# Two-layer trunk: linear recurrence, differential attention and convolutional gated MLP

A Trainium2 kernel in Tile, and a series of changes to it. Each change is traced through the code, then its result is given.

The kernel streams the weights of two layers through `raw` tiles by DMA and splits each into an F32R high part on ACT and a low remainder on DVE, which PE multiplies with activations split the same way. Each layer runs recurrent fronts, value projections, eight attention heads, an output projection and an MLP in two halves, and a closing norm writes the result. `blk` counts the weight blocks that PE has consumed; `steps` and `defer` queue functions by block number, and `run_due` emits them between matmuls, so issue order is fixed under `tc.manual_schedule()`. Wide accumulations use the two two-bank `ps_main` tiles, short ones the two one-bank `ps_t` slots, and most temporaries share the eight `t2` slots. The framework tracks reads and writes of every tile, adds the waits, and gives a slot to the next tile once all accesses to the former one are done.

## The inputs

The reference program's inputs, by name, type and shape:

~~~text
x: float32 [1, 256, 2048]
positions: int32 [1, 256]
attn_norm: float32 [2, 2048]
w_in: float32 [2, 2048, 5120]
lambda_q1: float32 [2, 64]
lambda_k1: float32 [2, 64]
lambda_q2: float32 [2, 64]
lambda_k2: float32 [2, 64]
subln: float32 [2, 128]
lru_conv_w: float32 [2, 4, 1024]
lru_conv_b: float32 [2, 1024]
gate_a_w: float32 [2, 8, 128, 128]
gate_a_b: float32 [2, 8, 128]
gate_x_w: float32 [2, 8, 128, 128]
gate_x_b: float32 [2, 8, 128]
lru_lambda: float32 [2, 1024]
lru_norm: float32 [2, 1024]
w_out: float32 [2, 2048, 2048]
mlp_norm: float32 [2, 2048]
w_up: float32 [2, 2048, 12288]
ffn_conv_w: float32 [2, 3, 12288]
ffn_conv_b: float32 [2, 12288]
w_down: float32 [2, 6144, 2048]
final_norm: float32 [2048]
~~~

## The kernel

This version passes the check below. Parts that the changes do not touch are left out, as marked.

~~~python
import math
from contextlib import ExitStack
import concourse.bass as bass
import concourse.tile as tile
from concourse import mybir
from concourse._compat import with_exitstack
F32 = mybir.dt.float32
F32R = mybir.dt.float32r
I32 = mybir.dt.int32
AF = mybir.ActivationFunctionType
ALU = mybir.AluOpType
AX = mybir.AxisListType
P = 128
D_MODEL = 2048
SEQ = 256
DEPTH = 2
HEADS = 8
QK_DIM = 64
V_DIM = 128
LRU = 1024
LT = LRU // P
D_FF = 6144
EPS = 1e-6
KD = D_MODEL // P
NPAIR = KD // 2
NPH = D_FF // P // 2
UB = 16
U_IN = 40
U_OUT = 16
U_UP = 96
U_DN = 48
U_LAYER = U_IN + U_OUT + U_UP + U_DN
C_LCW, C_LCB, C_GB, C_LAM, C_LN, C_LRU = 0, 32, 40, 56, 64, 72
C_AN, C_MN, C_SUB, C_FCW, C_FCB, C_LAYER = 72, 88, 104, 105, 393, 489
C_FN = DEPTH * C_LAYER
C_ALL = C_FN + 16
K_ID, K_MASK, K_INVF, K_SIGN, K_ALL = 0, 128, 256, 257, 258
LAM_INIT = [0.8 - 0.6 * math.exp(-0.3 * l) for l in range(DEPTH)]
TWO_PI = 2.0 * math.pi
# ... lines 40 to 42 left out
MAGIC = 12582912.0
TURNS = 4096.0
SB = 8
RUN = 16
HI_SHARE = 0.65
FIRST = 4
FINE = 2
LEAD = 4
FULL = (0, 1)
HI_LEAD = 5
LO_LEAD = 4
RAW_BUFS = 3
HI_BUFS = 7
LO_BUFS = 6
@with_exitstack
def trunk_kernel(ctx: ExitStack, tc: tile.TileContext, w, x, gains, pos, cst, kc, lamv, gw, out):
    nc = tc.nc
    pe, act, dve, pool, sync = nc.tensor, nc.scalar, nc.vector, nc.gpsimd, nc.sync
    const = ctx.enter_context(tc.tile_pool(name="const", bufs=1))
    rawp = ctx.enter_context(tc.tile_pool(name="raw", bufs=RAW_BUFS))
    hip = ctx.enter_context(tc.tile_pool(name="hi", bufs=HI_BUFS))
    lop = ctx.enter_context(tc.tile_pool(name="lo", bufs=LO_BUFS))
    xhp = ctx.enter_context(tc.tile_pool(name="xh", bufs=KD))
    actp = ctx.enter_context(tc.tile_pool(name="actp", bufs=24))
    t2 = ctx.enter_context(tc.tile_pool(name="t2", bufs=8))
    t1 = ctx.enter_context(tc.tile_pool(name="t1", bufs=3))
    rp = ctx.enter_context(tc.tile_pool(name="rp", bufs=1))
    sm = ctx.enter_context(tc.tile_pool(name="sm", bufs=16))
    ps_main = ctx.enter_context(tc.tile_pool(name="ps_main", bufs=2, space=bass.MemoryType.PSUM))
    ps_sc = ctx.enter_context(tc.tile_pool(name="ps_sc", bufs=1, space=bass.MemoryType.PSUM))
    ps_t = ctx.enter_context(tc.tile_pool(name="ps_t", bufs=2, space=bass.MemoryType.PSUM))
    def tmp2(name):
        return t2.tile([P, 2, SEQ + 3], F32, tag="t2", name=name)[:, :, 0:SEQ]
    def tmp1(name, n=SEQ):
        return t1.tile([P, SEQ], F32, tag="t1", name=name)[:, 0:n]
    def small(name, n):
        return sm.tile([P, 16], F32, tag="sm", name=name)[:, 0:n]
    gain_sb = const.tile([P, 2 * KD], F32, name="gain_sb")
    cst_sb = const.tile([P, C_ALL], F32, name="cst_sb")
    kc_sb = const.tile([P, K_ALL], F32, name="kc_sb")
    lam_sb = t2.tile([P, 2, SEQ + 3], F32, tag="t2", name="lam_sb").rearrange("p a b -> p (a b)")[
        :, 0:DEPTH * 4 * QK_DIM
    ]
    pos_sb = t1.tile([P, SEQ], I32, tag="t1", name="pos_sb")
    x_sb = [const.tile([P, 2, SEQ], F32, name=f"x{i}") for i in range(NPAIR)]
    trig_sb = const.tile([P, 2, SEQ], F32, name="trig_sb")
    ones = const.tile([P, 1], F32, name="ones")
    mones = const.tile([P, 1], F32, name="mones")
    mhalf = const.tile([P, 2], F32, name="mhalf")
    half_sb = const.tile([P, 1], F32, name="half_sb")
    hb_sb = const.tile([P, DEPTH, 2 * LT], F32, name="hb_sb")
    sp2_sb = const.tile([P, DEPTH, LT], F32, name="sp2_sb")
    decay_sb = const.tile([P, DEPTH, LT], F32, name="decay_sb")
    gsub_sb = const.tile([P, DEPTH], F32, name="gsub_sb")
    nlam_sb = const.tile([P, DEPTH], F32, name="nlam_sb")
    ident = kc_sb[:, K_ID:K_ID + P]
    def ccol(l, c, n=1):
        at = l * C_LRU + c if c < C_LRU else (DEPTH - 1) * C_LRU + l * (C_LAYER - C_LRU) + c
        return cst_sb[:, at:at + n]
    raw_t, hi_t, lo_t = {}, {}, {}
    half_unit = UB * P // 2
    PROJECTED = [(0, i) for i in range(NPAIR) if i not in FULL]
# ... lines 105 to 109 left out
    for l in range(DEPTH):
        b = l * U_LAYER
        if l == 0:
            for i in range(KD // 2):
                quarter, part = divmod(i, 2)
                cols = slice(part * half_unit, (part + 1) * half_unit)
                stream.append([(b + quarter, cols), (b + 16 + quarter, cols)])
            order = [4, 5, 20, *range(6, 16), 21, 22, 23]
        else:
            order = [*range(0, 8)]
            for quarter in range(4):
                order += [16 + quarter, 8 + 2 * quarter, 9 + 2 * quarter]
            order += [20, 21, 22, 23]
        order += [*range(24, U_IN)]
        for half, i in PROJECTED:
            order += [U_IN + 8 * h + i for h in ((0, 1) if half is None else (half,))]
        order += [*range(U_IN + U_OUT, U_LAYER)]
        stream += [[(b + i, slice(0, UB * P))] for i in order]
    n_units = len(stream)
    state = {"load": 0, "hi": 0, "lo": 0, "blk": 0, "at": 0, "seq": 0, "side": 0}
    def new_raw(v):
        raw_t[v] = rawp.tile([P, UB * P], F32, tag="raw", name=f"raw{v}")
        return raw_t[v]
    def load_to(u):
        while state["load"] <= min(u, n_units - 1):
            v = state["load"]
            raw, at = new_raw(v), 0
            for unit, cols in stream[v]:
                n = cols.stop - cols.start
                sync.dma_start(out=raw[:, at:at + n], in_=w[unit, :, cols])
                at += n
            state["load"] += 1
    n_split = n_units * UB // SB
    def raw_part(v):
        ru, part = divmod(v, UB // SB)
        return raw_t[ru][:, part * SB * P:(part + 1) * SB * P]
    def hi_to(u):
        while state["hi"] <= min(u, n_split - 1):
            v = state["hi"]
            hi_t[v] = hip.tile([P, SB * P], F32R, tag="hi", name=f"hi{v}")
            act.activation(out=hi_t[v], in_=raw_part(v), func=AF.Copy)
            state["hi"] += 1
    def lo_to(u):
        while state["lo"] <= min(u, n_split - 1):
            v = state["lo"]
            lo_t[v] = lop.tile([P, SB * P], F32R, tag="lo", name=f"lo{v}")
            dve.tensor_tensor(out=lo_t[v], in0=raw_part(v), in1=hi_t[v].bitcast(F32), op=ALU.subtract)
            if (v + 1) % (UB // SB) == 0:
                raw_t.pop(v // (UB // SB))
            state["lo"] += 1
    deferred = []
    def defer(n, fn):
        state["seq"] += 1
        deferred.append((state["blk"] + n, state["seq"], fn))
    def steps(*pairs):
        for n, fn in pairs:
            defer(n, fn)
    def run_due(everything=False):
        while True:
            due = [d for d in deferred if everything or d[0] <= state["blk"]]
            if not due:
                return
            d = min(due, key=lambda e: e[0])
            deferred.remove(d)
            d[2]()
    def passed(blocks):
        state["blk"] += blocks
    def next_blocks(n, timed=True):
        b = state["at"]
        u, s = divmod(b, SB)
        if s == 0:
            hi_t.pop(u - 1, None)
            lo_t.pop(u - 1, None)
            lo_to(u)
            hi_to(u + HI_LEAD)
        elif s == SB // 2:
            lo_to(u + LO_LEAD)
            load_to(state["lo"] // (UB // SB) + RAW_BUFS - 1)
        state["at"] += n
        if timed:
            run_due()
            passed(n)
        return hi_t[u][:, s * P:(s + n) * P], lo_t[u][:, s * P:(s + n) * P]
    def narrow_group(dst, table, keys):
        last = len(keys) - 1
        for i, key in enumerate(keys):
            wh, wl = next_blocks(1)
            o = table[key]
            pe.matmul(out=dst, lhsT=wh, rhs=o[:, 0], start=(i == 0), stop=False)
            pe.matmul(out=dst, lhsT=wh, rhs=o[:, 1], start=False, stop=False)
            pe.matmul(out=dst, lhsT=wl, rhs=o[:, 0], start=False, stop=(i == last))
    def wide_items(bank, table, keys, first=True, last=True):
        end = len(keys) - 1
        return [(bank, table, key, first and i == 0, last and i == end) for i, key in enumerate(keys)]
    def runs(items):
        for i in range(0, len(items), RUN):
            run(items[i:i + RUN])
    def run(items):
        sides = (0, 1) if state["side"] == 0 else (1, 0)
        state["side"] = sides[1]
        taken = []
        for side in sides:
            for i, (dst, table, key, first, last) in enumerate(items):
                if side == sides[0]:
                    taken.append(next_blocks(1, timed=False))
                run_due()
                if side == 0:
                    o = table[key].rearrange("p a b -> p (a b)")
                else:
                    dst, o = dst[:, 0:SEQ], table[key][:, 0]
                pe.matmul(
                    out=dst, lhsT=taken[i][side], rhs=o, start=first and side == sides[0],
                    stop=last and side == sides[1], skip_group_check=True,
                )
                passed(HI_SHARE if side == 0 else 1.0 - HI_SHARE)
    def evacuate(pb, dst, wait=0):
        def second_halves():
            act.activation(out=dst, in_=pb[:, :, SEQ:], func=AF.Copy)
        def first_halves():
            dve.tensor_tensor(out=dst, in0=pb[:, :, 0:SEQ], in1=dst, op=ALU.add)
        steps((wait + 1, second_halves), (wait + 4, first_halves))
    def single(name):
        return banks(name)[:, 0]
    def banks(name):
        return ps_main.tile([P, 2, 512], F32, tag="main", name=name)
    def tbank(name, n=512):
        return ps_t.tile([P, 512], F32, tag="t", name=name)[:, 0:n]
    xh = {}
    def split_high(pool_, tag, name, src, scale):
        t = pool_.tile([P, 2, SEQ], F32R, tag=tag, name=name)
        act.activation(out=t[:, 0], in_=src, func=AF.Copy, scale=scale)
        return t
    def split_low(t, src, scale):
        dve.scalar_tensor_tensor(
            out=t[:, 1], in0=src, scalar=scale, in1=t[:, 0].bitcast(F32), op0=ALU.mult, op1=ALU.subtract
        )
    class Sums:
        def __init__(self, name, width):
            self.name, self.width, self.n = name, width, 0
        def add(self, sq):
            if self.n == 0:
                self.acc = rp.tile([P, 2, SEQ], F32, tag="acc", name=f"acc_{self.name}", bufs=1)
                self.kept = sq
            elif self.n == 1:
                dve.tensor_tensor(out=self.acc, in0=self.kept, in1=sq, op=ALU.add)
                self.kept = None
            else:
                dve.tensor_tensor(out=self.acc, in0=self.acc, in1=sq, op=ALU.add)
            self.n += 1
        def fold(self):
            dve.tensor_tensor(out=self.acc[:, 0], in0=self.acc[:, 0], in1=self.acc[:, 1], op=ALU.add)
        def total(self):
            ps = tbank(f"ss_{self.name}", 2)
            for tb in range(2):
# ... lines 264 to 267 left out
        def column(self, sums):
# ... lines 269 to 273 left out
            self.col = rp.tile([P, 2], F32, tag=f"col_{self.name[0]}", name=f"col_{self.name}", bufs=2)
# ... lines 275 to 283 left out
        def to_row(self):
            pb = self.spread()
            self.row = rp.tile([P, SEQ], F32, tag=f"row_{self.name[0]}", name=f"row_{self.name}", bufs=1)
            act.activation(out=self.row, in_=pb, func=AF.Copy)
        def finish(self, start):
            steps((start, self.fold), (start + 8, self.total), (start + 17, self.to_row))
        def row2(self):
            return self.row.unsqueeze(1).to_broadcast([P, 2, SEQ])
    def setup_tables():
        n, f = tmp2("turns"), tmp2("rest")
        ang, many = tmp1("ang"), tmp1("many")
        def twice(t):
            return t.unsqueeze(1).to_broadcast([P, 2, SEQ])
        def angle():
            dve.tensor_copy(out=many, in_=pos_sb)
            dve.tensor_scalar(out=ang, in0=many, scalar1=kc_sb[:, K_INVF:K_INVF + 1], scalar2=None, op0=ALU.mult)
# ... lines 300 to 316 left out
        def reduced():
# ... lines 318 to 322 left out
            )
        def mirrored(side):
            pool.tensor_scalar(out=n, in0=f, scalar1=-1.0, scalar2=side * math.pi, op0=ALU.mult, op1=ALU.add)
        def folded(side):
            dve.tensor_tensor(out=f, in0=f, in1=n, op=ALU.min if side > 0 else ALU.max)
        def sines():
            act.activation(out=trig_sb, in_=f, func=AF.Sin)
        def signed():
            dve.tensor_scalar(
                out=trig_sb[:, 1], in0=trig_sb[:, 1], scalar1=kc_sb[:, K_SIGN:K_SIGN + 1], scalar2=None, op0=ALU.mult
            )
# ... lines 334 to 336 left out
        )
    def setup_decay():
        def both(c, n):
            return cst_sb[:, 0:DEPTH * C_LRU].rearrange("p (l c) -> p l c", l=DEPTH)[:, :, c:c + n]
        def vec(name):
            return small(name, DEPTH * LT).rearrange("p (l c) -> p l c", l=DEPTH)
        lam = both(C_LAM, LT)
        e, z, z2, q = (vec(name) for name in ("e", "z", "z2", "q"))
        def exps():
            act.activation(out=e, in_=lam, func=AF.Abs)
            act.activation(out=e, in_=e, func=AF.Exp, scale=-1.0)
# ... lines 348 to 364 left out
        steps((0, exps), (6, argument), (12, lambda: terms(8, 4)), (16, lambda: terms(4, 0)), (20, close))
    def setup_lambda():
        s = small("s", 2 * DEPTH)
        pairs = lam_sb.rearrange("p (m t b) -> p m t b", t=2, b=QK_DIM)
        def dots():
            pr = tmp2("pr")[:, 0].rearrange("p (m b) -> p m b", b=QK_DIM)
            dve.tensor_tensor(out=pr, in0=pairs[:, :, 0], in1=pairs[:, :, 1], op=ALU.mult)
            dve.reduce_sum(out=s, in_=pr, axis=AX.X)
        def exps():
            act.activation(out=s, in_=s, func=AF.Exp)
# ... lines 375 to 388 left out
    def lru_front(l, j):
        i = j % 2
        if i == 0:
            pair.clear()
            for name in ("gl", "th", "bx"):
                pair[name] = actp.tile([P, 2, SEQ], F32, tag="a", name=f"{name}{l}_{j}")
            pair["xc"] = tmp2(f"xc{l}_{j}")
        both = dict(pair)
        xc, gl = both["xc"][:, i], both["gl"][:, i]
        xg = t2.tile([P, 2, SEQ + 3], F32, tag="t2", name=f"xg{l}_{j}")
        xs, body = xg[:, 0], xg[:, :, 3:]
        cw = ccol(l, C_LCW + 4 * j, 4)
        pool.memset(xs[:, 0:3], 0.0)
        def scaled():
            dve.tensor_tensor(out=body, in0=body, in1=norms["n"].row2(), op=ALU.mult)
        def first_tap():
            act.activation(out=xc, in_=xs[:, 0:SEQ], func=AF.Identity, scale=cw[:, 0:1], bias=ccol(l, C_LCB + j))
            act.activation(out=gl, in_=body[:, 1], func=AF.Gelu_apprx_tanh)
        def taps():
            for t in range(1, 4):
                dve.scalar_tensor_tensor(
                    out=xc, in0=xs[:, t:t + SEQ], scalar=cw[:, t:t + 1], in1=xc, op0=ALU.mult, op1=ALU.add
                )
        def start(n=0):
            steps((n + 6, scaled), (n + 9, first_tap), (n + 13, taps))
            if i:
                lru_back(l, j - 1, both, n + 25)
        return body, start
    def lru_back(l, j0, both, n):
        gl, th, bx, xc = (both[name] for name in ("gl", "th", "bx", "xc"))
        y = bx
        tl = {}
        def gates():
            tl["gp"] = [tbank(f"gp{l}_{j0 + i}") for i in range(2)]
            for i in range(2):
                for g in range(2):
                    pe.matmul(
                        out=tl["gp"][i][:, g * SEQ:(g + 1) * SEQ], lhsT=gate_w[g * LT + j0 + i], rhs=xc[:, i],
                        start=True, stop=True,
                    )
            if j0 == LT - 2:
                gate_w.clear()
        def tanhs(i):
            j, gp, tr = j0 + i, tl["gp"][i], th[:, i]
            if i == 0:
                tl["ti"], tl["u"] = tmp2(f"ti{l}_{j0}"), tmp2(f"u{l}_{j0}")
            sp, rate = sp2_sb[:, l, j:j + 1], decay_sb[:, l, j:j + 1]
            act.activation(out=tr, in_=gp[:, 0:SEQ], func=AF.Tanh, scale=0.5, bias=hb_sb[:, l, j:j + 1])
            act.activation(
                out=tl["ti"][:, i], in_=gp[:, SEQ:], func=AF.Tanh, scale=0.5, bias=hb_sb[:, l, LT + j:LT + j + 1]
            )
            act.activation(out=tl["u"][:, i], in_=tr, func=AF.Exp, scale=rate, bias=rate)
            act.activation(out=tr, in_=tr, func=AF.Tanh, scale=sp, bias=sp)
        def guess():
            act.activation(out=tl["u"], in_=tl["u"], func=AF.Identity, scale=0.5, bias=half_sb)
        def gated():
            dve.scalar_tensor_tensor(out=bx, in0=tl["ti"], scalar=1.0, in1=xc, op0=ALU.add, op1=ALU.mult)
        def invert():
            t, u = tl["ti"], tl["u"]
            dve.scalar_tensor_tensor(out=t, in0=th, scalar=1.0, in1=u, op0=ALU.add, op1=ALU.mult)
            dve.scalar_tensor_tensor(out=u, in0=t, scalar=2.0, in1=u, op0=ALU.subtract, op1=ALU.mult)
        def root():
            tl["sq"] = tmp2(f"sq{l}_{j0}")
            act.activation(out=tl["sq"], in_=th, func=AF.Sqrt)
        def decay():
            act.activation(out=th, in_=tl["u"], func=AF.Identity, scale=-2.0, bias=mones)
        def force():
            sq = tl["sq"]
            dve.scalar_tensor_tensor(out=sq, in0=sq, scalar=-1.0, in1=tl["u"], op0=ALU.mult, op1=ALU.mult)
            dve.tensor_tensor(out=bx, in0=sq, in1=bx, op=ALU.mult)
# ... lines 459 to 463 left out
        def gate():
            dve.tensor_tensor(out=y, in0=tl["sq"], in1=gl, op=ALU.mult)
            lru_y[j0] = y
        def square():
            act.activation(out=gl, in_=y, func=AF.Square)
        def summed():
            lru_sums[l].add(gl)
            if j0 == LT - 2:
                lru_sums[l].finish(12)
                for p in range(0, LT, 2):
                    lru_split(l, p, 36 + 20 * p)
        steps(
            (n, gates), (n + 4, lambda: tanhs(0)), (n + 8, lambda: tanhs(1)), (n + 11, guess), (n + 12, root),
            (n + 19, gated), (n + 20, invert), (n + 24, decay), (n + 26, force), (n + 31, scans), (n + 34, gate),
            (n + 40, square), (n + 46, summed),
        )
    lru_y = {}
    def lru_split(l, j0, start):
        parts = {}
        def scaled():
            y = lru_y[j0]
            dve.tensor_tensor(out=y, in0=y, in1=lru_sums[l].row2(), op=ALU.mult)
        def high():
            for i in range(2):
                parts[i] = split_high(actp, "a", f"ml{l}_{j0 + i}", lru_y[j0][:, i], ccol(l, C_LN + j0 + i))
        def low():
            y = lru_y.pop(j0)
            for i in range(2):
                split_low(parts[i], y[:, i], ccol(l, C_LN + j0 + i))
                mixed[HEADS + j0 + i] = parts[i]
        steps((start, scaled), (start + 3, high), (start + 7, low))
    lru_sums = {}
    SEG = ((0, P), (P, 3 * P))
    vals = {}
    def attention(l, h, tabs):
# ... lines 499 to 507 left out
        def turns():
            dve.stream_shuffle(rot, qk, [(i + 16) % 32 for i in range(32)])
            dve.tensor_tensor(out=qk, in0=qk, in1=cr, op=ALU.mult)
        def rope():
            dve.tensor_tensor(out=rot, in0=rot, in1=sr, op=ALU.mult)
            dve.tensor_tensor(out=qk, in0=qk, in1=rot, op=ALU.add)
        def scores():
            s = tl["s"] = ps_sc.tile([P, 2, 512], F32, tag="sc", name=f"s{l}_{h}")
# ... lines 516 to 531 left out
        def exps():
            s = tl["s"]
            tl["p"] = [
                actp.tile([P, 4 * P], F32, tag="a", name=f"pr{l}_{h}_{c}")[:, 0:3 * P] for c in range(2)
# ... lines 536 to 547 left out
        def second():
            p1 = tl["p"][1]
            for qb, (a, b) in enumerate(SEG):
                act.activation(out=p1[:, a:b], in_=p1[:, a:b], func=AF.Copy, scale=tot[:, qb, 1:2])
# ... lines 552 to 563 left out
        def turned():
            tl["at"] = t2.tile([P, 4 * P + 6], F32, tag="t2", name=f"at_sb{l}_{h}")[:, 0:3 * P]
            act.activation(out=tl["at"], in_=tl["tb"], func=AF.Copy)
        def values():
            at, ob = tl["at"], tbank(f"ob{l}_{h}", 2 * P)
            g, c = divmod(h, 4)
            v = [vals[g, tb][:, c * P:(c + 1) * P] for tb in range(2)]
            pe.matmul(out=ob[:, 0:P], lhsT=at[:, 0:P], rhs=v[0], start=True, stop=True)
            pe.matmul(out=ob[:, P:], lhsT=at[:, P:2 * P], rhs=v[0], start=True, stop=False)
            pe.matmul(out=ob[:, P:], lhsT=at[:, 2 * P:], rhs=v[1], start=False, stop=True)
            tl["ob"] = ob
# ... lines 575 to 578 left out
        def mean():
            dve.tensor_scalar(out=ss, in0=ss, scalar1=1.0 / V_DIM, scalar2=EPS, op0=ALU.mult, op1=ALU.add)
            pool.tensor_tensor(out=rs, in0=ss, in1=mhalf, op=ALU.pow)
        def normed():
            for qb, r in enumerate(quarters):
                act.activation(out=tl["o"][:, r], in_=tl["ob"][:, r], func=AF.Copy, scale=rs[:, qb:qb + 1])
        def back():
            tb = tl["tb"] = tbank(f"ot{l}_{h}", SEQ)
            for qb, r in enumerate(quarters):
                pe.transpose(out=tb[:, r], in_=tl["o"][:, r], identity=ident)
        def high():
            tl["m"] = split_high(actp, "a", f"ma{l}_{h}", tl["tb"], gsub_sb[:, l:l + 1])
        def low():
            split_low(tl["m"], tl["tb"], gsub_sb[:, l:l + 1])
            mixed[h] = tl["m"]
        def start():
            if h == HEADS - 1:
                a, b, c = 19, 51, 83
            else:
                a, b, c = 22, 54, 98
            steps(
                (5, turns), (8, rope), (a, scores), (a + 3, maxima), (a + 10, exps), (a + 16, weights),
                (a + 19, second), (a + 22, difference), (b, turn), (b + 3, turned), (b + 12, values), (b + 15, squares),
                (b + 19, mean), (b + 24, normed), (c, back), (c + 3, high), (c + 7, low),
            )
        return qk, start
    hidden = {}
    def mlp_front(l, i):
        us = t2.tile([P, 2, SEQ + 3], F32, tag="t2", name=f"us{l}_{i}")
        pool.memset(us[:, :, 1:3], 0.0)
        body = us[:, :, 3:]
        def scaled(s=None, source=None):
            dst, row = (body, norms["m"].row2()) if s is None else (body[:, s], norms["m"].row)
            dve.tensor_tensor(out=dst, in0=dst if source is None else source, in1=row, op=ALU.mult)
        cc = tmp2(f"cc{l}_{i}")
        tiles = (i, 2 * NPH + i)
        t = actp.tile([P, 2, SEQ], F32R, tag="a", name=f"h{l}_{i}")
        def first_tap(s):
            act.activation(
                out=cc[:, s], in_=us[:, s, 1:SEQ + 1], func=AF.Identity, scale=ccol(l, C_FCW + 3 * tiles[s]),
                bias=ccol(l, C_FCB + tiles[s]),
            )
        def taps(s):
            for j in range(1, 3):
                dve.scalar_tensor_tensor(
                    out=cc[:, s], in0=us[:, s, j + 1:j + 1 + SEQ], scalar=ccol(l, C_FCW + 3 * tiles[s] + j),
                    in1=cc[:, s], op0=ALU.mult, op1=ALU.add,
                )
        def gelu():
            act.activation(out=cc[:, 0], in_=cc[:, 0], func=AF.Gelu_apprx_tanh)
        def close():
            dve.tensor_tensor(out=cc[:, 0], in0=cc[:, 0], in1=cc[:, 1], op=ALU.mult)
        def high():
            act.activation(out=t[:, 0], in_=cc[:, 0], func=AF.Copy)
        def low():
            dve.tensor_tensor(out=t[:, 1], in0=cc[:, 0], in1=t[:, 0].bitcast(F32), op=ALU.subtract)
            hidden[i] = t
        def start():
            steps(
                (5, scaled), (8, lambda: first_tap(0)), (8, lambda: first_tap(1)), (11, lambda: taps(0)),
                (12, lambda: taps(1)), (14, gelu), (18, close), (20, high), (23, low),
            )
        def by_halves(pair):
            one = pair(0)
            runs(wide_items(one, xh, features))
            steps(
                (1, lambda: act.activation(out=body[:, 0], in_=one[:, SEQ:], func=AF.Copy)),
                (3, lambda: dve.tensor_tensor(out=body[:, 0], in0=one[:, 0:SEQ], in1=body[:, 0], op=ALU.add)),
                (5, lambda: scaled(0)), (7, lambda: first_tap(0)), (9, lambda: taps(0)), (11, gelu),
            )
            two = pair(1)[:, 0:SEQ]
            narrow_group(two, xh, features)
            steps(
                (0, lambda: scaled(1, two)), (1, lambda: first_tap(1)), (3, lambda: taps(1)), (6, close),
                (8, high), (10, low),
            )
        return body, start, by_halves
    def next_operand(k, gain, tag):
        xk = x_sb[k // 2][:, k % 2]
        xh[k] = split_high(xhp, "xh", f"xh{tag}_{k}", xk, gain)
        split_low(xh[k], xk, gain)
    def square_pair(i, sums):
        sq = tmp2(f"xq_{sums.name}_{i}")
        act.activation(out=sq, in_=x_sb[i], func=AF.Square)
        sums.add(sq)
    norms = {}
    features = range(KD)
    def wide_pair(name, made):
        pb = banks(name)
        runs([item for s in range(2) for item in wide_items(pb[:, s], xh, features)])
        evacuate(pb, made[0])
        made[1]()
    def value_step(pv, k, wh, wl):
        for tb in range(2):
            run_due()
# ... lines 674 to 678 left out
    def value_banks(l, g):
        return ps_sc.tile([P, 2, 512], F32, tag="sc", name=f"pv{l}_{g}")
    def value_quarter(l, g, quarter, pv):
        for k in range(4 * quarter, 4 * quarter + 4):
            wh, wl = next_blocks(4, timed=False)
            value_step(pv, k, wh, wl)
        if quarter == 3:
            defer(4, lambda: values_out(l, g, pv))
    def values_out(l, g, pv):
        for tb in range(2):
            v = actp.tile([P, 512], F32, tag="a", name=f"v{l}_{g}_{tb}")
            act.activation(out=v, in_=pv[:, tb], func=AF.Copy, scale=norms["n"].col[:, tb:tb + 1])
            vals[g, tb] = v
    def first_stage():
# ... lines 693 to 698 left out
        def part(table, u, g, k):
            at = (k % 2) * 4 * P
            return table[2 * u + g][:, at:at + 4 * P]
        def prepare(k):
# ... lines 703 to 709 left out
            for g in range(2):
                v = 2 * u + g
                if k % 2 == 0:
                    hi_t[v] = hip.tile([P, SB * P], F32R, tag="hi", name=f"hi{v}")
                    lo_t[v] = lop.tile([P, SB * P], F32R, tag="lo", name=f"lo{v}")
# ... lines 715 to 719 left out
                )
        def recurrent(k, side):
            u = k // 2
            for s in range(4):
                run_due()
                dst = rb[s // 2][:, s % 2]
                if side == 0:
                    pe.matmul(
                        out=dst, lhsT=part(hi_t, u, 0, k)[:, s * P:(s + 1) * P], rhs=xh[k].rearrange("p a b -> p (a b)"),
                        start=(k == 0), stop=(k == KD - 1), skip_group_check=True,
                    )
                else:
                    pe.matmul(
                        out=dst[:, 0:SEQ], lhsT=part(lo_t, u, 0, k)[:, s * P:(s + 1) * P], rhs=xh[k][:, 0],
                        start=False, stop=False, skip_group_check=True,
                    )
                passed(HI_SHARE if side == 0 else 1.0 - HI_SHARE)
        def values(k):
            value_step(pv, k, part(hi_t, k // 2, 1, k), part(lo_t, k // 2, 1, k))
        for k in range(0, KD + LEAD, 2):
            if k < KD:
                prepare(k)
                prepare(k + 1)
                raw_t.pop(k // 2, None)
                square_pair(k // 2, n)
                load_to(k // 2 + RAW_BUFS)
                if k == KD - 2:
                    n.finish(24)
            if k >= LEAD:
                i = k - LEAD
                if i == 0:
                    for kk in (0, 1):
                        for side in range(2):
                            recurrent(kk, side)
                        values(kk)
                else:
                    for kk, side in ((i, 0), (i, 1), (i + 1, 1), (i + 1, 0)):
                        recurrent(kk, side)
                if i == KD - 2:
                    for j, (body, start) in enumerate(fronts):
                        evacuate(rb[j], body, 4 * j)
                        start(6 + 6 * j)
                if i:
                    for kk in (i, i + 1):
                        values(kk)
                for g in range(2):
                    hi_t.pop(i + g)
                    lo_t.pop(i + g)
                if i >= KD - 6:
                    hi_to(tiles + (i - KD + 6) + 1)
                    lo_to(tiles + (i - KD + 6))
        state["at"] = tiles * SB
        defer(4, lambda: values_out(0, 0, pv))
    gate_w = {}
    def load_gates(l):
        for i in range(4):
            t = actp.tile([P, 4, P], F32, tag="a", name=f"gw{l}_{i}")
            sync.dma_start(out=t, in_=gw[l][:, 4 * i:4 * i + 4])
            for b in range(4):
                gate_w[4 * i + b] = t[:, b]
    def later_inputs():
        load_gates(0)
        sync.dma_start(out=kc_sb[:, P:], in_=kc[:, P:])
        sync.dma_start(out=pos_sb, in_=pos[0].partition_broadcast(P))
        sync.dma_start(out=cst_sb[:, DEPTH * C_LRU:], in_=cst[:, DEPTH * C_LRU:])
        sync.dma_start(out=lam_sb, in_=lamv[0].partition_broadcast(P))
    def add_group(pb, k):
        xk = x_sb[k // 2][:, k % 2]
        for s in range(2):
            dve.tensor_tensor(out=xk, in0=pb[:, s * SEQ:(s + 1) * SEQ], in1=xk, op=ALU.add)
    def add_pair(pb, i):
        for s in range(2):
            dve.tensor_tensor(out=x_sb[i], in0=pb[:, :, s * SEQ:(s + 1) * SEQ], in1=x_sb[i], op=ALU.add)
    def final_gain(k):
        xk = x_sb[k // 2][:, k % 2]
        act.activation(out=xk, in_=xk, func=AF.Copy, scale=cst_sb[:, C_FN + k:C_FN + k + 1])
    def closing_norm(pb):
        n = norms["n"]
        ss = [tbank(f"ss_last_{tb}", 1) for tb in range(2)]
        sq = tmp2("sq_last")
        def add_square(s):
            act.activation(out=sq[:, s], in_=x_sb[-1][:, s], func=AF.Square)
        def add_sums(src, start=False, stop=False):
            for tb in range(2):
                pe.matmul(out=ss[tb], lhsT=src[:, tb * P:(tb + 1) * P], rhs=ones, start=start, stop=stop)
        add_square(0)
        final_gain(KD - 2)
        steps(
            (2, n.fold), (12, lambda: add_sums(n.acc[:, 0], start=True)), (14, lambda: add_sums(sq[:, 0])),
        )
        narrow_group(pb[:, 0:SEQ], hidden, range(NPH, 2 * NPH))
        dve.tensor_tensor(out=x_sb[-1][:, 1], in0=pb[:, 0:SEQ], in1=x_sb[-1][:, 1], op=ALU.add)
        add_square(1)
        add_sums(sq[:, 1], stop=True)
        final_gain(KD - 1)
        n.column(ss)
        rows = n.spread().unsqueeze(1).to_broadcast([P, 2, SEQ])
        for i in range(NPAIR):
            dve.tensor_tensor(out=x_sb[i], in0=x_sb[i], in1=rows, op=ALU.mult)
            (sync if i % 2 else nc.scalar).dma_start(out=out[:, 2 * i:2 * i + 2], in_=x_sb[i])
    def wake_clock():
        zeros = actp.tile([P, 2, SEQ], F32, tag="a", name="zeros")
        dve.memset(zeros, 0.0)
        woken = tbank("woken")
        for _ in range(2):
            pe.matmul(out=woken, lhsT=zeros[:, 0, 0:P], rhs=zeros, start=True, stop=True)
        seen = small("seen", 1)
        defer(8, lambda: dve.tensor_copy(out=seen, in_=woken[:, 0:1]))
    with tc.manual_schedule():
        nc.scalar.dma_start(out=gain_sb, in_=gains)
        for k in range(2 * FINE):
            u, part = divmod(k, 2)
            raw = new_raw(u) if part == 0 else raw_t[u]
            if k and part == 0:
                sync.dma_start(out=x_sb[u], in_=x[:, k:k + 2])
            for g in range(2):
                if k == 0:
                    sync.dma_start(out=x_sb[0][:, g], in_=x[:, g])
                unit, cols = stream[u][g]
                at = cols.start + part * 4 * P
                sync.dma_start(
                    out=raw[:, g * half_unit + part * 4 * P:g * half_unit + (part + 1) * 4 * P],
                    in_=w[unit, :, at:at + 4 * P],
                )
            del raw
        state["load"] = FINE
        for i in range(FINE, NPAIR):
            sync.dma_start(out=x_sb[i], in_=x[:, 2 * i:2 * i + 2])
            if i < RAW_BUFS:
                load_to(i)
        sync.dma_start(out=cst_sb[:, 0:DEPTH * C_LRU], in_=cst[:, 0:DEPTH * C_LRU])
        sync.dma_start(out=kc_sb[:, 0:P], in_=kc[:, 0:P])
        dve.memset(ones, 1.0)
        dve.memset(mones, -1.0)
        dve.memset(mhalf, -0.5)
        dve.memset(half_sb, 0.5)
        norms["n"] = Sums("n_first", D_MODEL)
# ... lines 857 to 859 left out
        for l in range(DEPTH):
            last = l == DEPTH - 1
            lru_sums[l] = Sums(f"l{l}", LRU)
            norm = norms["n"]
            if l:
                load_gates(l)
            else:
                defer(24, later_inputs)
                defer(60, setup_decay)
                defer(100, setup_lambda)
                defer(150, setup_tables)
                first_stage()
            for j in range(0 if l else 2, LT):
                wide_pair(f"rb{l}_{j}", lru_front(l, j))
                if l and 3 <= j < LT - 1:
                    if j == 3:
                        pv = value_banks(l, 0)
                    value_quarter(l, 0, j - 3, pv)
                if l == 0 and j == 2:
                    pv = value_banks(l, 1)
                    value_quarter(l, 1, 0, pv)
            if l:
                pv = value_banks(l, 1)
            for quarter in range(1 - l, 4):
                value_quarter(l, 1, quarter, pv)
            tabs = rp.tile([P, 2, SEQ], F32, tag="tabs", name=f"tabs{l}", bufs=1)
            dve.tensor_tensor(out=tabs, in0=trig_sb, in1=norm.row2(), op=ALU.mult)
            for h in range(HEADS):
                wide_pair(f"qk{l}_{h}", attention(l, h, tabs))
            mn = norms["m"] = Sums(f"m{l}", D_MODEL)
            for n, (half, i) in enumerate(PROJECTED):
                if n == len(PROJECTED) - 1:
                    for s in range(2):
                        k, pb = 2 * i + s, single(f"po{l}_{half}_{i}_{s}")
                        runs(wide_items(pb, mixed, range(HEADS)))
                        add_group(pb, k)
                        next_operand(k, ccol(l, C_MN + k), f"m{l}")
                    square_pair(i, mn)
                    break
                pb = banks(f"po{l}_{half}_{i}")
                items = [[], []]
                for s in range(2):
                    if half != 1:
                        items[s] += [wide_items(pb[:, s], mixed, range(HEADS, HEADS + LT), last=half is not None)]
                    if half != 0:
                        items[s] += [wide_items(pb[:, s], mixed, range(HEADS), first=half is not None)]
                runs([item for parts in zip(*items) for part in parts for item in part])
                add_pair(pb, i)
                if half != 0:
                    for k in (2 * i, 2 * i + 1):
                        next_operand(k, ccol(l, C_MN + k), f"m{l}")
                    square_pair(i, mn)
            mixed.clear()
            mn.finish(13)
            for half in range(2):
                for i in range(half * NPH, (half + 1) * NPH):
                    made = mlp_front(l, i)
                    if i % NPH == NPH - 1:
                        made[2](lambda s: banks(f"pu{l}_{i}_{s}")[:, 0])
                    else:
                        wide_pair(f"pu{l}_{i}", made)
                if half:
                    norms["n"] = Sums("n_last" if last else f"n{l}", D_MODEL)
                keys = range(half * NPH, (half + 1) * NPH)
                def arrived(k):
                    if half and not last:
                        next_operand(k, ccol(l + 1, C_AN + k), f"n{l}")
                for i in range(NPAIR):
                    if i < NPAIR - 1:
                        pb = banks(f"pd{l}_{half}_{i}")
                        runs([item for s in range(2) for item in wide_items(pb[:, s], hidden, keys)])
                        add_pair(pb, i)
                        for k in (2 * i, 2 * i + 1):
                            arrived(k)
                    elif last and half:
                        pb = single(f"pd{l}_{half}_{i}_0")
                        runs(wide_items(pb, hidden, keys))
                        add_group(pb, 2 * i)
                        break
                    else:
                        pb = [single(f"pd{l}_{half}_{i}_{s}") for s in range(2)]
                        both = [item for b in pb for item in wide_items(b, hidden, keys)]
                        runs(both[:2 * RUN])
                        defer(2, lambda k=2 * i, pb=pb: add_group(pb[0], k))
                        defer(4, lambda k=2 * i: arrived(k))
                        runs(both[2 * RUN:])
                        add_group(pb[1], 2 * i + 1)
                        arrived(2 * i + 1)
                    if half:
                        square_pair(i, norms["n"])
                        if last:
                            for k in (2 * i, 2 * i + 1):
                                final_gain(k)
                if not (last and half):
                    hidden.clear()
            if not last:
                norms["n"].finish(13)
        closing_norm(single("pd_closing"))
def _feature_order():
    rows = []
    for c in range(2):
        for quad in range(2):
            for half in range(2):
                rows += [c * QK_DIM + half * 32 + quad * 16 + i for i in range(16)]
    return rows
def _weight_stream(np, w_in, w_out, w_up, w_down):
    units = np.empty((DEPTH * U_LAYER, P, UB, P), np.float32)
    order = np.array(_feature_order())
    for l in range(DEPTH):
        b = l * U_LAYER
        wi = w_in[l].reshape(KD, P, U_IN, P)
# ... lines 971 to 978 left out
        for h in range(HEADS):
            units[b + 24 + 2 * h] = wi[:, :, h][:, :, order].transpose(1, 0, 2)
            units[b + 25 + 2 * h] = wi[:, :, HEADS + h][:, :, order].transpose(1, 0, 2)
        b += U_IN
# ... lines 983 to 996 left out
def _columns(np, a):
    a = np.asarray(a)
    return np.ascontiguousarray(a.reshape(-1, P).T)
# ... lines 1000 to 1003 left out
):
# ... lines 1005 to 1049 left out
    args = [
        nc.dram_tensor(n, a.shape, mybir.dt.from_np(a.dtype), kind="ExternalInput").ap() for n, a in arrays.items()
    ]
    args.append(nc.dram_tensor("out_0", (P, KD, SEQ), F32, kind="ExternalOutput").ap())
# ... lines 1054 to 1059 left out
~~~

## The check

Each version is built for the chip and then run in the instruction-level simulator with its race detector on. The run must end, and the outputs must be finite and agree with the reference within bounds. A version can fail by a data race (a PSUM bank conflict among them), a semaphore race, a deadlock, NaN or inf, wrong values, a read of memory that it has not written, or a refusal by the build. The simulator fills memory that was never written with NaN and refuses most reads of bytes that still belong to an earlier tile. Tile gives a tile its slot at its first write; tiles of one tag take their slots in the order in which the code first writes them, while other ready work may be reordered; a deadlock over slots is found when the kernel is built.

## Change 1, to the kernel above

~~~diff
--- before.py
+++ after.py
@@ -758,7 +758,7 @@
                 if i == KD - 2:
                     for j, (body, start) in enumerate(fronts):
                         evacuate(rb[j], body, 4 * j)
-                        start(6 + 6 * j)
+                        start(10 + 6 * j)
                 if i:
                     for kk in (i, i + 1):
                         values(kk)
@@ -843,6 +843,7 @@
                 )
             del raw
         state["load"] = FINE
+        sync.dma_start(out=cst_sb[:, 0:DEPTH * C_LRU], in_=cst[:, 0:DEPTH * C_LRU])
         for i in range(FINE, NPAIR):
             sync.dma_start(out=x_sb[i], in_=x[:, 2 * i:2 * i + 2])
             if i < RAW_BUFS:
~~~

The change delays the deferred steps of the first-stage fronts by four blocks and adds an earlier DMA of the first `DEPTH * C_LRU` columns of `cst_sb`, keeping the later one. Two things are to be checked: whether both DMAs into `cst_sb` are ordered against each other and against every reader, and whether the `t2` slots held longer by `xg` still come free for later tiles.

The added `sync.dma_start(out=cst_sb[:, 0:DEPTH * C_LRU], in_=cst[:, 0:DEPTH * C_LRU])` and the kept one write the same 144 columns from the same source. Between them stand only `x_sb` loads and `load_to(i)`, so no reader of `cst_sb` falls between. The Trainium skill's DMA page says that one queue does not order two DMAs' writes; the framework records the write-after-write pair and makes the second wait for the first. The readers, `ccol` and `both` in `setup_decay`, are issued from `first_stage()` on and wait for the second. `later_inputs` writes columns from 144 up.

Counted from `start`, front j runs `first_tap` at 19 + 6j and `taps` at 23 + 6j, so the last reads of the two `xg` tiles are at 23 and 29. `lru_back` takes its offset from the same argument: `ti` and `u` are claimed at 45 and `sq` at 53, still behind those reads. Before that, once the squares of `square_pair` are summed, two `xg`, `xc`, the next front's `xg`, `lam_sb` and `pr` make six tiles for eight slots. The next `xg` starts with `pool.memset`, which waits on Pool, while `first_tap` and `taps` run on ACT and DVE, so no circle forms.

Verdict: it passes the check.

Result: the version passed the check.

## Change 2, on top of change 1

~~~diff
--- before.py
+++ after.py
@@ -228,8 +228,6 @@
         def first_halves():
             dve.tensor_tensor(out=dst, in0=pb[:, :, 0:SEQ], in1=dst, op=ALU.add)
         steps((wait + 1, second_halves), (wait + 4, first_halves))
-    def single(name):
-        return banks(name)[:, 0]
     def banks(name):
         return ps_main.tile([P, 2, 512], F32, tag="main", name=name)
     def tbank(name, n=512):
@@ -412,7 +410,7 @@
         def start(n=0):
             steps((n + 6, scaled), (n + 9, first_tap), (n + 13, taps))
             if i:
-                lru_back(l, j - 1, both, n + 25)
+                lru_back(l, j - 1, both, n + (25 if l else 30))
         return body, start
     def lru_back(l, j0, both, n):
         gl, th, bx, xc = (both[name] for name in ("gl", "th", "bx", "xc"))
@@ -594,6 +592,8 @@
         def start():
             if h == HEADS - 1:
                 a, b, c = 19, 51, 83
+            elif h == 0:
+                a, b, c = 22, 63, 98
             else:
                 a, b, c = 22, 54, 98
             steps(
@@ -744,7 +744,7 @@
                 square_pair(k // 2, n)
                 load_to(k // 2 + RAW_BUFS)
                 if k == KD - 2:
-                    n.finish(24)
+                    n.finish(32)
             if k >= LEAD:
                 i = k - LEAD
                 if i == 0:
@@ -843,7 +843,6 @@
                 )
             del raw
         state["load"] = FINE
-        sync.dma_start(out=cst_sb[:, 0:DEPTH * C_LRU], in_=cst[:, 0:DEPTH * C_LRU])
         for i in range(FINE, NPAIR):
             sync.dma_start(out=x_sb[i], in_=x[:, 2 * i:2 * i + 2])
             if i < RAW_BUFS:
@@ -891,7 +890,7 @@
             for n, (half, i) in enumerate(PROJECTED):
                 if n == len(PROJECTED) - 1:
                     for s in range(2):
-                        k, pb = 2 * i + s, single(f"po{l}_{half}_{i}_{s}")
+                        k, pb = 2 * i + s, tbank(f"po{l}_{half}_{i}_{s}")
                         runs(wide_items(pb, mixed, range(HEADS)))
                         add_group(pb, k)
                         next_operand(k, ccol(l, C_MN + k), f"m{l}")
@@ -916,7 +915,7 @@
                 for i in range(half * NPH, (half + 1) * NPH):
                     made = mlp_front(l, i)
                     if i % NPH == NPH - 1:
-                        made[2](lambda s: banks(f"pu{l}_{i}_{s}")[:, 0])
+                        made[2](lambda s: tbank(f"pu{l}_{i}_{s}"))
                     else:
                         wide_pair(f"pu{l}_{i}", made)
                 if half:
@@ -933,12 +932,12 @@
                         for k in (2 * i, 2 * i + 1):
                             arrived(k)
                     elif last and half:
-                        pb = single(f"pd{l}_{half}_{i}_0")
+                        pb = banks(f"pd{l}_{half}_{i}_0")[:, 0]
                         runs(wide_items(pb, hidden, keys))
                         add_group(pb, 2 * i)
                         break
                     else:
-                        pb = [single(f"pd{l}_{half}_{i}_{s}") for s in range(2)]
+                        pb = [tbank(f"pd{l}_{half}_{i}_{s}") for s in range(2)]
                         both = [item for b in pb for item in wide_items(b, hidden, keys)]
                         runs(both[:2 * RUN])
                         defer(2, lambda k=2 * i, pb=pb: add_group(pb[0], k))
@@ -955,7 +954,7 @@
                     hidden.clear()
             if not last:
                 norms["n"].finish(13)
-        closing_norm(single("pd_closing"))
+        closing_norm(banks("pd_closing")[:, 0])
 def _feature_order():
     rows = []
     for c in range(2):
~~~

The change moves several one-bank accumulations from `ps_main` to `ps_t`, lengthens three deferred delays, and drops the earlier of two loads into `cst_sb`. Two things are to be checked: whether the two `ps_t` slots serve these accumulations and the deferred `tbank` users without a circular wait, and whether `to_row` under `n.finish(32)` makes `row` before `scaled` reads it.

In the last projection each `po` bank collects 8 keys, and `add_group(pb, k)` on DVE follows in code; `mn.finish(13)`, whose `total` comes 21 blocks later, is queued after both. Head 7's `back` at 83 is read out by `low` at 90, and the six `(0, i)` projections alone take 96 blocks. `by_halves` holds `one` and `two`, emptied by steps at 1 and 3 and at 0; no other step of `mlp_front` calls `tbank`. The `pd` pair fills both slots, and `add_group` empties each before `norms["n"].finish(13)` asks for one. `closing_norm` takes its accumulator from `banks`, which leaves both slots to `ss_last_0` and `ss_last_1`. Head 0's `values`, now at 75, is read out by `normed` at 87 and its `back` at 98 by `low` at 105, while head 1, 32 blocks later, claims at 86 and 98, so two slots suffice. None of these claims stands ahead of the instruction that frees its slot.

`n.finish(32)`, called at k = 14, puts `to_row` at 32 + 17 = 49. From there to `start(10 + 6 * j)` the `recurrent` calls pass 3 × 8 = 24 blocks, and `values` for k = 10 to 13 takes four weight blocks each, 16 more. Front 0's `scaled` therefore falls at 40 + 16 = 56, seven blocks after `row` exists, and front 1's at 62.

Verdict: it passes the check.

Result: the version passed the check.

## Change 3, on top of change 2

~~~diff
--- before.py
+++ after.py
@@ -954,7 +954,7 @@
                     hidden.clear()
             if not last:
                 norms["n"].finish(13)
-        closing_norm(banks("pd_closing")[:, 0])
+        closing_norm(tbank("pd_closing"))
 def _feature_order():
     rows = []
     for c in range(2):
~~~

The change takes the closing accumulator `pd_closing` from `ps_t` through `tbank` instead of from `ps_main` through `banks`. Two things are to be checked: whether the deferred `add_sums` with `start=True` is issued before the other sums into `ss`, and whether the two `ps_t` slots can serve `pd_closing`, `ss_last_0` and `ss_last_1` over their lifetimes in PE order.

The deferred steps put `add_sums(n.acc[:, 0], start=True)` at block 12 and `add_sums(sq[:, 0])` at 14; `add_sums(sq[:, 1], stop=True)` stands in code after the whole `narrow_group`. The starting sums come first, and each `ss` tile has a bank of its own, so that place holds.

`narrow_group` walks 24 keys with three matmuls each, and `next_blocks(1)` calls `run_due()` before each key. Its first matmul, with `start=(i == 0)`, gives `pd_closing` one of the two `ps_t` slots. After 12 keys, 36 matmuls, block 12 is reached and `add_sums` runs its loop: `ss[0]` takes the second slot, and the matmul into `ss[1]` asks for a third.

`pd_closing` is freed by the DVE add into `x_sb[-1][:, 1]`, which needs the other 36 matmuls of the group. `ss[0]` is freed by `n.column(ss)`, which needs `add_sums(sq[:, 1], stop=True)`. All of these stand behind the waiting matmul on PE, whose issue order is fixed under `tc.manual_schedule()`. Both holders wait for PE and PE waits for a holder: the slots deadlock.

Verdict: it deadlocks.

Result: the version deadlocked.

~~~text
DeadlockException: Deadlock detected!
Tile ss_last_1_20712 (needed by I-20754, InstMatmult from kernel.py::804) is waiting for a slot of tag 't' of pool 'ps_t' (bufs=2); all of that tag's slots are held by pd_closing_20710, ss_last_0_20711.
If the tiles on a line above must be live at the same time, raise bufs= for their tag or give some of them another tag.
  line 1054, in kernel: with tile.TileContext(nc) as tc:
~~~

## Change 4, on top of change 2

~~~diff
--- before.py
+++ after.py
@@ -114,7 +114,7 @@
                 quarter, part = divmod(i, 2)
                 cols = slice(part * half_unit, (part + 1) * half_unit)
                 stream.append([(b + quarter, cols), (b + 16 + quarter, cols)])
-            order = [4, 5, 20, *range(6, 16), 21, 22, 23]
+            order = [*range(4, 16), 20, 21, 22, 23]
         else:
             order = [*range(0, 8)]
             for quarter in range(4):
@@ -126,7 +126,7 @@
         order += [*range(U_IN + U_OUT, U_LAYER)]
         stream += [[(b + i, slice(0, UB * P))] for i in order]
     n_units = len(stream)
-    state = {"load": 0, "hi": 0, "lo": 0, "blk": 0, "at": 0, "seq": 0, "side": 0}
+    state = {"load": 0, "hi": 0, "lo": 0, "blk": 0, "at": 0, "seq": 0, "side": 0, "hold": False}
     def new_raw(v):
         raw_t[v] = rawp.tile([P, UB * P], F32, tag="raw", name=f"raw{v}")
         return raw_t[v]
@@ -181,6 +181,9 @@
             hi_t.pop(u - 1, None)
             lo_t.pop(u - 1, None)
             lo_to(u)
+        if state["hold"]:
+            pass
+        elif s == 0:
             hi_to(u + HI_LEAD)
         elif s == SB // 2:
             lo_to(u + LO_LEAD)
@@ -410,7 +413,7 @@
         def start(n=0):
             steps((n + 6, scaled), (n + 9, first_tap), (n + 13, taps))
             if i:
-                lru_back(l, j - 1, both, n + (25 if l else 30))
+                lru_back(l, j - 1, both, n + (25 if l else 27))
         return body, start
     def lru_back(l, j0, both, n):
         gl, th, bx, xc = (both[name] for name in ("gl", "th", "bx", "xc"))
@@ -467,9 +470,9 @@
         def summed():
             lru_sums[l].add(gl)
             if j0 == LT - 2:
-                lru_sums[l].finish(12)
+                lru_sums[l].finish(18)
                 for p in range(0, LT, 2):
-                    lru_split(l, p, 36 + 20 * p)
+                    lru_split(l, p, 80 + 20 * p)
         steps(
             (n, gates), (n + 4, lambda: tanhs(0)), (n + 8, lambda: tanhs(1)), (n + 11, guess), (n + 12, root),
             (n + 19, gated), (n + 20, invert), (n + 24, decay), (n + 26, force), (n + 31, scans), (n + 34, gate),
@@ -744,7 +747,7 @@
                 square_pair(k // 2, n)
                 load_to(k // 2 + RAW_BUFS)
                 if k == KD - 2:
-                    n.finish(32)
+                    steps((24, n.fold), (40, n.total), (49, n.to_row))
             if k >= LEAD:
                 i = k - LEAD
                 if i == 0:
@@ -843,11 +846,11 @@
                 )
             del raw
         state["load"] = FINE
+        sync.dma_start(out=cst_sb[:, 0:DEPTH * C_LRU], in_=cst[:, 0:DEPTH * C_LRU])
         for i in range(FINE, NPAIR):
             sync.dma_start(out=x_sb[i], in_=x[:, 2 * i:2 * i + 2])
             if i < RAW_BUFS:
                 load_to(i)
-        sync.dma_start(out=cst_sb[:, 0:DEPTH * C_LRU], in_=cst[:, 0:DEPTH * C_LRU])
         sync.dma_start(out=kc_sb[:, 0:P], in_=kc[:, 0:P])
         dve.memset(ones, 1.0)
         dve.memset(mones, -1.0)
@@ -865,8 +868,8 @@
                 load_gates(l)
             else:
                 defer(24, later_inputs)
-                defer(60, setup_decay)
-                defer(100, setup_lambda)
+                defer(18, setup_decay)
+                defer(64, setup_lambda)
                 defer(150, setup_tables)
                 first_stage()
             for j in range(0 if l else 2, LT):
@@ -889,12 +892,14 @@
             mn = norms["m"] = Sums(f"m{l}", D_MODEL)
             for n, (half, i) in enumerate(PROJECTED):
                 if n == len(PROJECTED) - 1:
+                    state["hold"] = True
                     for s in range(2):
                         k, pb = 2 * i + s, tbank(f"po{l}_{half}_{i}_{s}")
                         runs(wide_items(pb, mixed, range(HEADS)))
                         add_group(pb, k)
                         next_operand(k, ccol(l, C_MN + k), f"m{l}")
                     square_pair(i, mn)
+                    state["hold"] = False
                     break
                 pb = banks(f"po{l}_{half}_{i}")
                 items = [[], []]
~~~

The change reorders layer 0's weight units, pauses split-ahead during the last projection, loads part of `cst_sb` earlier, and retimes normalization, setup and LRU steps. Two things are to be checked: whether `lru_split`, starting at `80 + 20 * p`, fills `mixed` before the projection reads it, and whether `order` matches the sequence of `wide_pair` and `value_quarter` calls in layer 0.

`lru_split` is queued by `summed`, which for the last layer-0 pair falls 27 + 46 = 73 blocks after `rb0_7`. Its final `low`, for p = 6, comes at 73 + 80 + 120 + 7 = 280. Before the projection come three value quarters of 16 weight blocks and eight head pairs of 32, which is 304 blocks, so `mixed` is filled in time. `to_row` of the LRU sums at 73 + 18 + 17 = 108 also precedes the first `scaled` at 153.

`order` is now `[*range(4, 16), 20, 21, 22, 23]`, and `next_blocks` hands units out strictly in that sequence. The calls are unchanged: `rb0_2`, then `value_quarter(l, 1, 0, pv)` under `if l == 0 and j == 2:`, then `rb0_3` to `rb0_7`, then quarters 1 to 3. A wide pair takes two units and a quarter takes one. `rb0_2` gets 4 and 5, but quarter 0 gets 6 where its unit is 20. `rb0_3` gets 7 and 8 for 6 and 7, each later pair is likewise one unit ahead, and `rb0_7` gets 15 and 20.

Both lists hold 16 units, so quarters 1 to 3 and everything after realign. Every unit is real data: the values of heads 4 to 7 and five recurrent pairs are finite but computed from the wrong weights.

Verdict: it gives wrong values.

Result: the version gave wrong values.

~~~text
output 0 (1, 256, 2048): relative error 1.113e+00 (under 2e-2 is asked for); farthest at (0, 136, 885): 28.481550216674805 for -14.984580039978027
~~~

## Change 5, on top of change 2

~~~diff
--- before.py
+++ after.py
@@ -126,7 +126,7 @@
         order += [*range(U_IN + U_OUT, U_LAYER)]
         stream += [[(b + i, slice(0, UB * P))] for i in order]
     n_units = len(stream)
-    state = {"load": 0, "hi": 0, "lo": 0, "blk": 0, "at": 0, "seq": 0, "side": 0}
+    state = {"load": 0, "hi": 0, "lo": 0, "blk": 0, "at": 0, "seq": 0, "side": 0, "hold": False}
     def new_raw(v):
         raw_t[v] = rawp.tile([P, UB * P], F32, tag="raw", name=f"raw{v}")
         return raw_t[v]
@@ -181,6 +181,9 @@
             hi_t.pop(u - 1, None)
             lo_t.pop(u - 1, None)
             lo_to(u)
+        if state["hold"]:
+            pass
+        elif s == 0:
             hi_to(u + HI_LEAD)
         elif s == SB // 2:
             lo_to(u + LO_LEAD)
@@ -410,7 +413,7 @@
         def start(n=0):
             steps((n + 6, scaled), (n + 9, first_tap), (n + 13, taps))
             if i:
-                lru_back(l, j - 1, both, n + (25 if l else 30))
+                lru_back(l, j - 1, both, n + (25 if l else 27))
         return body, start
     def lru_back(l, j0, both, n):
         gl, th, bx, xc = (both[name] for name in ("gl", "th", "bx", "xc"))
@@ -467,9 +470,9 @@
         def summed():
             lru_sums[l].add(gl)
             if j0 == LT - 2:
-                lru_sums[l].finish(12)
+                lru_sums[l].finish(18)
                 for p in range(0, LT, 2):
-                    lru_split(l, p, 36 + 20 * p)
+                    lru_split(l, p, 50 + 22 * p)
         steps(
             (n, gates), (n + 4, lambda: tanhs(0)), (n + 8, lambda: tanhs(1)), (n + 11, guess), (n + 12, root),
             (n + 19, gated), (n + 20, invert), (n + 24, decay), (n + 26, force), (n + 31, scans), (n + 34, gate),
@@ -744,7 +747,7 @@
                 square_pair(k // 2, n)
                 load_to(k // 2 + RAW_BUFS)
                 if k == KD - 2:
-                    n.finish(32)
+                    steps((24, n.fold), (40, n.total), (49, n.to_row))
             if k >= LEAD:
                 i = k - LEAD
                 if i == 0:
@@ -758,7 +761,7 @@
                 if i == KD - 2:
                     for j, (body, start) in enumerate(fronts):
                         evacuate(rb[j], body, 4 * j)
-                        start(10 + 6 * j)
+                        start(6 + 6 * j)
                 if i:
                     for kk in (i, i + 1):
                         values(kk)
@@ -847,7 +850,6 @@
             sync.dma_start(out=x_sb[i], in_=x[:, 2 * i:2 * i + 2])
             if i < RAW_BUFS:
                 load_to(i)
-        sync.dma_start(out=cst_sb[:, 0:DEPTH * C_LRU], in_=cst[:, 0:DEPTH * C_LRU])
         sync.dma_start(out=kc_sb[:, 0:P], in_=kc[:, 0:P])
         dve.memset(ones, 1.0)
         dve.memset(mones, -1.0)
@@ -865,8 +867,8 @@
                 load_gates(l)
             else:
                 defer(24, later_inputs)
-                defer(60, setup_decay)
-                defer(100, setup_lambda)
+                defer(18, setup_decay)
+                defer(64, setup_lambda)
                 defer(150, setup_tables)
                 first_stage()
             for j in range(0 if l else 2, LT):
@@ -889,12 +891,14 @@
             mn = norms["m"] = Sums(f"m{l}", D_MODEL)
             for n, (half, i) in enumerate(PROJECTED):
                 if n == len(PROJECTED) - 1:
+                    state["hold"] = True
                     for s in range(2):
                         k, pb = 2 * i + s, tbank(f"po{l}_{half}_{i}_{s}")
                         runs(wide_items(pb, mixed, range(HEADS)))
                         add_group(pb, k)
                         next_operand(k, ccol(l, C_MN + k), f"m{l}")
                     square_pair(i, mn)
+                    state["hold"] = False
                     break
                 pb = banks(f"po{l}_{half}_{i}")
                 items = [[], []]
~~~

The change pauses split-ahead during the last projection, retimes normalization, setup, front and LRU steps, and removes a DMA into the first `DEPTH * C_LRU` columns of `cst_sb`. Two things are to be checked: whether `n.to_row` makes `row` before the fronts' `scaled` steps read it, and whether every column of `cst_sb` that is read has been written by a DMA.

At k = 14 the steps put `n.fold` at 24, `n.total` at 40 and `n.to_row` at 49. Up to `start(6 + 6 * j)` the `recurrent` calls pass 24 blocks and `values` for k = 10 to 13 takes 16 weight blocks. Front 0's `scaled` falls at 40 + 12 = 52, after `row` exists, and front 1's at 58.

`cst_sb` has `C_ALL` columns. The version it starts from fills them with two DMAs: one for `0:DEPTH * C_LRU`, that is 0 to 143, and the one in `later_inputs` for `DEPTH * C_LRU:`. The diff deletes the first and adds none, so the only remaining write to `cst_sb` begins at column 144.

The low columns are still read. `setup_decay`, due at block 18, builds `lam = both(C_LAM, LT)`: with `C_LAM` 56 and a layer stride of 72 these are columns 56 to 63 and 128 to 135. Its step at offset 0, `exps`, runs `act.activation(out=e, in_=lam, func=AF.Abs)`. No wait can help, since no instruction ever writes those bytes. `first_tap` and `taps` of front 0 would read columns 0 to 3 through `ccol` the same way. On a chip the decay rates and convolution taps would come from whatever SBUF held.

Verdict: it reads memory that it has not written, or goes out of bounds.

Result: the version read memory that it had not written, or went out of bounds.

~~~text
RuntimeError: Attempt to read data for sbuf tensor cst_sb_95 (id: 7) accessed memory that's uninitialized
~~~
